# Moving the transposes of the triangular inversion in the delta-rule mixer from the tensor engine to 32×32 block transposes on the vector engine

A Trainium2 kernel in raw Bass, reviewed for correctness before it was run.

## The reference

~~~python
import math
import jax
import jax.numpy as jnp
from jax import lax
import numpy as np
D_MODEL = 1024
BATCH = 1
SEQ = 256
DEPTH = 2
DEC_BATCH = 8
DEC_SEQ = 8
PAST_LEN = 2048
PAGE_SIZE = 128
N_META = 16
GDN_HEADS = 4
GDN_DK = 128
GDN_DV = 128
GDN_QK_W = GDN_HEADS * GDN_DK
GDN_V_W = GDN_HEADS * GDN_DV
GDN_CONV = 4
GDN_CONV_CH = 2 * GDN_QK_W + GDN_V_W
CHUNK = 64
SC_CH = D_MODEL - GDN_V_W
SC_CONV = 3
D_FF = 2816
NORM_EPS = 1e-6
L2_EPS = 1e-6
OFF_Q = 0
OFF_K = OFF_Q + GDN_QK_W
OFF_V = OFF_K + GDN_QK_W
OFF_Z = OFF_V + GDN_V_W
OFF_BETA = OFF_Z + GDN_V_W
OFF_A = OFF_BETA + GDN_HEADS
OFF_B = OFF_A + GDN_HEADS
OFF_C = OFF_B + SC_CH
OFF_H = OFF_C + SC_CH
PROJ_W = OFF_H + SC_CH
kernel_name = "hymba_gdn_shortconv_macaron_step"
def rms_norm(x, gain):
    xf = x.astype(jnp.float32)
    y = xf * lax.rsqrt(jnp.mean(xf * xf, axis=-1, keepdims=True) + NORM_EPS)
    return (y * gain.astype(jnp.float32)).astype(x.dtype)
def l2_normalize(x):
    return x * lax.rsqrt(jnp.sum(x * x, axis=-1, keepdims=True) + L2_EPS)
def causal_dw_conv(x_ext, w):
    width = w.shape[0]
    t = x_ext.shape[1] - width + 1
    out = x_ext[:, 0:t] * w[0]
    for i in range(1, width):
        out = out + x_ext[:, i:i + t] * w[i]
    return out
def swiglu(x, w_gate, w_up, w_down):
    return (jax.nn.silu(x @ w_gate) * (x @ w_up)) @ w_down
def gdn_chunks(q, k, v, beta, g, s0, chunk):
    bsz, t, h, _ = q.shape
    n = t // chunk
    def blocks(a):
        return jnp.moveaxis(a.reshape((bsz, n, chunk) + a.shape[2:]), 3, 1)
    qb, kb, vb, bb, gb = blocks(q), blocks(k), blocks(v), blocks(beta), blocks(g)
    G = jnp.cumsum(gb, axis=-1)
    idx = jnp.arange(chunk)
    strict = idx[:, None] > idx[None, :]
    incl = idx[:, None] >= idx[None, :]
    diff = G[..., :, None] - G[..., None, :]
    d_strict = jnp.exp(jnp.where(strict, diff, -jnp.inf))
    d_incl = jnp.exp(jnp.where(incl, diff, -jnp.inf))
    kk = jnp.einsum('bhnid,bhnjd->bhnij', kb, kb)
    tmat = bb[..., :, None] * kk * d_strict + jnp.eye(chunk, dtype=jnp.float32)
    u = lax.linalg.triangular_solve(tmat, bb[..., None] * vb, left_side=True, lower=True)
    w = lax.linalg.triangular_solve(tmat, (bb * jnp.exp(G))[..., None] * kb, left_side=True, lower=True)
    qk = jnp.einsum('bhnid,bhnjd->bhnij', qb, kb) * d_incl
    q_dec = qb * jnp.exp(G)[..., None]
    k_tail = kb * jnp.exp(G[..., -1:] - G)[..., None]
    e_last = jnp.exp(G[..., -1])
    xs = tuple(jnp.moveaxis(a, 2, 0) for a in (q_dec, k_tail, u, w, qk, e_last))
    def step(s, inp):
        qd, kt, uc, wc, qkc, el = inp
        nv = uc - jnp.einsum('bhlk,bhkv->bhlv', wc, s)
        o = jnp.einsum('bhlk,bhkv->bhlv', qd, s) + jnp.einsum('bhij,bhjv->bhiv', qkc, nv)
        s = el[..., None, None] * s + jnp.einsum('bhlk,bhlv->bhkv', kt, nv)
        return s, o
    s, o = lax.scan(step, s0, xs)
    o = jnp.transpose(o, (1, 0, 3, 2, 4)).reshape(bsz, t, h, o.shape[-1])
    return o, s
def mixer(h, conv_gdn_buf, sconv_buf, s0, segments, w_in, w_out, conv_gdn, conv_sc, a_log, dt_bias, gdn_norm):
    bsz, t, _ = h.shape
    f32 = jnp.float32
    proj = h @ w_in
    qkv = proj[..., OFF_Q:OFF_Z]
    z = proj[..., OFF_Z:OFF_BETA]
    b_raw = proj[..., OFF_BETA:OFF_A]
    a_raw = proj[..., OFF_A:OFF_B]
    gate_b = proj[..., OFF_B:OFF_C]
    gate_c = proj[..., OFF_C:OFF_H]
    h_in = proj[..., OFF_H:PROJ_W]
    qkv_ext = jnp.concatenate([conv_gdn_buf.astype(qkv.dtype), qkv], axis=1)
    new_conv_gdn = qkv_ext[:, qkv_ext.shape[1] - (GDN_CONV - 1):]
    qkv = jax.nn.silu(causal_dw_conv(qkv_ext, conv_gdn)).astype(f32)
    q = l2_normalize(qkv[..., :GDN_QK_W].reshape(bsz, t, GDN_HEADS, GDN_DK)) * (GDN_DK ** -0.5)
    k = l2_normalize(qkv[..., GDN_QK_W:2 * GDN_QK_W].reshape(bsz, t, GDN_HEADS, GDN_DK))
    v = qkv[..., 2 * GDN_QK_W:].reshape(bsz, t, GDN_HEADS, GDN_DV)
    beta = jax.nn.sigmoid(b_raw.astype(f32))
    g = -jnp.exp(a_log.astype(f32)) * jax.nn.softplus(a_raw.astype(f32) + dt_bias.astype(f32))
    s = s0.astype(f32)
    outs = []
    start = 0
    for length, chunk in segments:
        sl = slice(start, start + length)
        o_seg, s = gdn_chunks(q[:, sl], k[:, sl], v[:, sl], beta[:, sl], g[:, sl], s, chunk)
        outs.append(o_seg)
        start += length
    o = jnp.concatenate(outs, axis=1) if len(outs) > 1 else outs[0]
    o = o * lax.rsqrt(jnp.mean(o * o, axis=-1, keepdims=True) + NORM_EPS) * gdn_norm.astype(f32)
    o = o * jax.nn.silu(z.astype(f32).reshape(bsz, t, GDN_HEADS, GDN_DV))
    o = o.reshape(bsz, t, GDN_V_W).astype(h.dtype)
    u = gate_c * h_in
    u_ext = jnp.concatenate([sconv_buf.astype(u.dtype), u], axis=1)
    new_sconv = u_ext[:, u_ext.shape[1] - (SC_CONV - 1):]
    y_sc = gate_b * causal_dw_conv(u_ext, conv_sc)
    out = jnp.concatenate([o, y_sc], axis=-1) @ w_out
    return out, s, new_conv_gdn, new_sconv
def trunk(x, state_gdn, cache_gdn_conv, cache_sconv, segments, w_in, w_out, conv_gdn, conv_sc,
          a_log, dt_bias, gdn_norm, norm_gains, ffn1_gate, ffn1_up, ffn1_down, ffn2_gate, ffn2_up, ffn2_down):
    states, convs, sconvs = [], [], []
    for l in range(DEPTH):
        ng = norm_gains[l]
        x = x + 0.5 * rms_norm(swiglu(rms_norm(x, ng[0]), ffn1_gate[l], ffn1_up[l], ffn1_down[l]), ng[1])
        mix, s, cg, cs = mixer(rms_norm(x, ng[2]), cache_gdn_conv[l], cache_sconv[l], state_gdn[l], segments,
                               w_in[l], w_out[l], conv_gdn[l], conv_sc[l], a_log[l], dt_bias[l], gdn_norm[l])
        x = x + rms_norm(mix, ng[3])
        x = x + 0.5 * rms_norm(swiglu(rms_norm(x, ng[4]), ffn2_gate[l], ffn2_up[l], ffn2_down[l]), ng[5])
        states.append(s)
        convs.append(cg)
        sconvs.append(cs)
    return x, jnp.stack(states), jnp.stack(convs), jnp.stack(sconvs)
def setup_inputs(seed: int = 0) -> dict:
    key = jax.random.key(seed)
    ks = jax.random.split(key, 20)
    nrm = jax.random.normal
    dt = jnp.exp(jax.random.uniform(ks[9], (DEPTH, GDN_HEADS), minval=math.log(1e-3), maxval=math.log(1e-1)))
    return {
        "x_prompt": nrm(ks[0], (BATCH, SEQ, D_MODEL), jnp.float32),
        "x_sample": nrm(ks[1], (DEC_BATCH, DEC_SEQ, D_MODEL), jnp.float32),
        "state_gdn": 0.1 * nrm(ks[2], (DEPTH, DEC_BATCH, GDN_HEADS, GDN_DK, GDN_DV), jnp.float32),
        "cache_gdn_conv": nrm(ks[3], (DEPTH, DEC_BATCH, GDN_CONV - 1, GDN_CONV_CH), jnp.float32),
        "cache_sconv": nrm(ks[4], (DEPTH, DEC_BATCH, SC_CONV - 1, SC_CH), jnp.float32),
        "meta_tokens": nrm(ks[5], (N_META, D_MODEL), jnp.float32),
        "w_in": nrm(ks[6], (DEPTH, D_MODEL, PROJ_W), jnp.float32) * D_MODEL ** -0.5,
        "w_out": nrm(ks[7], (DEPTH, D_MODEL, D_MODEL), jnp.float32) * D_MODEL ** -0.5,
        "conv_gdn": nrm(ks[8], (DEPTH, GDN_CONV, GDN_CONV_CH), jnp.float32) * GDN_CONV ** -0.5,
        "conv_sc": nrm(ks[10], (DEPTH, SC_CONV, SC_CH), jnp.float32) * SC_CONV ** -0.5,
        "a_log": jnp.log(jax.random.uniform(ks[11], (DEPTH, GDN_HEADS), minval=1.0, maxval=16.0)),
        "dt_bias": dt + jnp.log(-jnp.expm1(-dt)),
        "gdn_norm": 1.0 + 0.01 * nrm(ks[12], (DEPTH, GDN_DV), jnp.float32),
        "norm_gains": 1.0 + 0.01 * nrm(ks[13], (DEPTH, 6, D_MODEL), jnp.float32),
        "ffn1_gate": nrm(ks[14], (DEPTH, D_MODEL, D_FF), jnp.float32) * D_MODEL ** -0.5,
        "ffn1_up": nrm(ks[15], (DEPTH, D_MODEL, D_FF), jnp.float32) * D_MODEL ** -0.5,
        "ffn1_down": nrm(ks[16], (DEPTH, D_FF, D_MODEL), jnp.float32) * D_FF ** -0.5,
        "ffn2_gate": nrm(ks[17], (DEPTH, D_MODEL, D_FF), jnp.float32) * D_MODEL ** -0.5,
        "ffn2_up": nrm(ks[18], (DEPTH, D_MODEL, D_FF), jnp.float32) * D_MODEL ** -0.5,
        "ffn2_down": nrm(ks[19], (DEPTH, D_FF, D_MODEL), jnp.float32) * D_FF ** -0.5,
    }
def reference(x_prompt, x_sample, state_gdn, cache_gdn_conv, cache_sconv, meta_tokens, w_in, w_out,
              conv_gdn, conv_sc, a_log, dt_bias, gdn_norm, norm_gains, ffn1_gate, ffn1_up, ffn1_down,
              ffn2_gate, ffn2_up, ffn2_down):
    weights = (w_in, w_out, conv_gdn, conv_sc, a_log, dt_bias, gdn_norm, norm_gains,
               ffn1_gate, ffn1_up, ffn1_down, ffn2_gate, ffn2_up, ffn2_down)
    bsz, seq, _ = x_prompt.shape
    meta = jnp.broadcast_to(meta_tokens.astype(x_prompt.dtype)[None], (bsz, N_META, D_MODEL))
    xp = jnp.concatenate([meta, x_prompt], axis=1)
    zero_state = jnp.zeros((DEPTH, bsz, GDN_HEADS, GDN_DK, GDN_DV), jnp.float32)
    zero_conv = jnp.zeros((DEPTH, bsz, GDN_CONV - 1, GDN_CONV_CH), x_prompt.dtype)
    zero_sconv = jnp.zeros((DEPTH, bsz, SC_CONV - 1, SC_CH), x_prompt.dtype)
    yp, state_p, conv_p, sconv_p = trunk(xp, zero_state, zero_conv, zero_sconv,
                                         ((N_META, N_META), (seq, CHUNK)), *weights)
    dec_seq = x_sample.shape[1]
    ys, state_s, conv_s, sconv_s = trunk(x_sample, state_gdn, cache_gdn_conv, cache_sconv,
                                         ((dec_seq, dec_seq),), *weights)
    y_prompt = yp[:, N_META:]
    return (y_prompt, ys, state_p.astype(state_gdn.dtype), conv_p, sconv_p,
            state_s.astype(state_gdn.dtype), conv_s, sconv_s)
_drawn_inputs = setup_inputs
def setup_inputs(seed=0):
    import zlib
    import numpy as np
    out = dict(_drawn_inputs(seed))
    spreads = {}
    factors = {}
    for name, (base, spread) in spreads.items():
        noise = np.random.default_rng([zlib.crc32(name.encode()), seed]).standard_normal(out[name].shape)
        drawn = base * np.exp(spread * noise) if base else spread * noise
        out[name] = jnp.asarray(drawn.astype(out[name].dtype))
    for name, factor in factors.items():
        out[name] = (out[name] * factor).astype(out[name].dtype)
    return out
~~~

## The kernel before

This version passed the check below.

Parts that the change does not touch are left out, as marked.

~~~python
import itertools
from contextlib import ExitStack
import numpy as np
import concourse.bass as bass
from concourse import mybir
F32 = mybir.dt.float32
F32R = mybir.dt.float32r
ALU = mybir.AluOpType
ACT = mybir.ActivationFunctionType
P = 128
DEPTH = 2
D_MODEL = 1024
KT = D_MODEL // P
HEADS = 4
N_PROMPT, N_META = 256, 16
SEQS, SEQ_T = 8, 8
N_SAMPLE = SEQS * SEQ_T
T = N_PROMPT + N_SAMPLE + N_META
TT = 3
TP = TT * P
C_TILE = 2
META_AT = N_SAMPLE
D_FF = 2816
FT = D_FF // P
DH = FT // 2
QKV_T = 12
GW, SW = 4, 3
EPS = 1e-6
BARRED = -1e4
G_HIST, S_HIST = GW - 1, SW - 1
G_SEQ0, S_SEQ0 = G_HIST + N_META + N_PROMPT, S_HIST + N_META + N_PROMPT
G_STEP, S_STEP = G_HIST + SEQ_T, S_HIST + SEQ_T
G_LEN, S_LEN = G_SEQ0 + SEQS * G_STEP, S_SEQ0 + SEQS * S_STEP
N_UP, N_DOWN, N_IN, N_OUT = FT, 2 * KT, 14, 4
A_LEN, D_LEN = 2 * KT * P, DH * P
AT_UP = (0, N_UP + N_DOWN + N_IN + N_OUT)
AT_DOWN = (N_UP, N_UP + N_DOWN + N_IN + N_OUT + N_UP)
AT_IN = N_UP + N_DOWN
AT_OUT = AT_IN + N_IN
CHUNKS = 2 * (N_UP + N_DOWN) + N_IN + N_OUT
FIRST_CHUNK = (AT_UP[0], AT_IN, AT_UP[1])
LAST_CHUNK = (AT_IN - 1, AT_UP[1] - 1, CHUNKS - 1)
SLOTS = 3
OUT_BANK = [2, 0, 1, 3]
PR_UP = (0, N_UP + N_DOWN + 2 * N_IN + 2 * N_OUT)
PR_DOWN = (N_UP, PR_UP[1] + N_UP)
PR_IN = N_UP + N_DOWN
PR_OUT = PR_IN + 2 * N_IN
PRODUCTS = 2 * (N_UP + N_DOWN) + 2 * N_IN + 2 * N_OUT
C_GAIN, C_CG, C_CS, C_GN = 0, 48, 96, 108
N_PAR = 109
MASKS = ["ident", "ones", "incl_full", "incl_seq", "same_seq", "pair",
         "lv2", "lv4", "lv8", "lv8_meta", "lv16", "lv32", "lv64", "pick",
         "bar_full", "bar_seq"]
PICK_AT = 2 * HEADS - 1
LEVELS = {0: [2, 4, 8, 16, 32, 64], 1: [2, 4, 8, 16, 32, 64], 2: [2, 4, 8]}
ORDER = [2, 0, 1]
PARTS = 3
PART_KT = [(0, 3), (3, 6), (6, KT)]
LAG = 2
PER_SLOT = 2
NO_PRODUCTS = ("unit", "o_inv", "o_low", "spread", "mirror")
READ_AT, OUT_AT = 38, 49
TILES = [("qkv", n) for n in range(6)] + [("z", 0), ("qkv", 6), ("qkv", 7), ("z", 1), ("qkv", 8), ("z", 2), ("qkv", 9), ("z", 3),
                                         ("qkv", 10), ("qkv", 11)] + [("b", n) for n in range(4)]
for n in range(4):
    TILES += [("c", n), ("h", n)]
TILE_OF = {tile: i for i, tile in enumerate(TILES)}
HALVED = {c for c in range(CHUNKS) if not any(at <= c < at + N_DOWN for at in AT_DOWN)}
PIECE = list(itertools.accumulate([2 if c in HALVED else 1 for c in range(CHUNKS)], initial=0))
def end_of_chunk(c):
# ... lines 72 to 77 left out
    return D_LEN if any(at <= c < at + N_DOWN for at in AT_DOWN) else A_LEN
def delta_stages():
    after = {("kst",): [(("vt", C_TILE), LAG)]}
    for n, t in enumerate(ORDER):
        levels = LEVELS[t]
        after["vt", t] = []
        after["unit", t] = []
        after["nt", t] = [(("unit", t), 1)]
        for m in levels:
            after["x", t, m] = [(("nt", t) if m == 2 else ("y", t, m // 2), LAG)]
            if m < levels[-1]:
                after["y", t, m] = [(("x", t, m), LAG)]
                after["mirror", t, m] = [(("y", t, m), LAG)]
            else:
                after["yt", t, m] = [(("x", t, m), LAG)]
            if m > 2:
                after["yt" if m == levels[-1] else "y", t, m].append((("mirror", t, m // 2), LAG))
        after["kt", t] = [(("x", t, levels[-1]), 1)]
        if n > 0:
            after["ks", t] = [(("st", ORDER[n - 1]), LAG), (("vt", t), LAG)]
        read = ("ks", t) if n > 0 else ("kst",)
        after["nv", t] = [(("yt", t, levels[-1]), LAG), (read, LAG), (("vt", t), LAG)]
        after["o", t] = [(("nv", t), LAG), (("kt", t), LAG)]
        after["st", t] = [(("o", t), 0), (("kt", t), LAG)]
        after["o_cols", t] = [(("o", t), LAG)]
        after["o_inv", t] = [(("o_cols", t), LAG)]
        after["rob", t] = [(("o_inv", t), 1)]
        after["o_low", t] = [(("rob", t), 1)]
    after["st", C_TILE] = [(("nv", C_TILE), LAG), (("kt", C_TILE), LAG)]
    pairs = [(h, half) for h in range(HEADS) for half in range(2)]
    for k, (h, half) in enumerate(pairs):
        after["spread", h, half] = [(("o", C_TILE), LAG)]
        after["sn", h, half] = [(("spread", h, half), 1)]
        if k > 0:
            after["spread", h, half].append((("spread", *pairs[k - 1]), 1))
            after["sn", h, half].append((("sn", *pairs[k - 1]), 1))
        if k > 1:
            after["spread", h, half].append((("sn", *pairs[k - 2]), 1))
    return after
def mixer_steps():
# ... lines 118 to 195 left out
    for now in range(end):
        i, p = first + now // PARTS, now % PARTS
        steps.append(("part", i, p))
        if p == PARTS - 1:
            steps.append(("evac", i))
        fillers = fill(now)
        steps += sum(fillers[:1], []) + slot_work[now] + sum(fillers[1:], [])
    now, tail = end, [("finish",)]
    while left:
        assert now < end + 20
        steps += sum(fill(now), [])
        if tail:
            steps.append(tail.pop())
        now += 1
    steps += tail + [("out_o", 0), ("out_o", 1), ("out_o", 2), ("out", 0), ("out", 1), ("out_o", 3)]
    return steps + [("out", m) for m in range(2, KT)]
EVACUATED_BY = {
    "gate_rows": "dve", "cum": "act", "gb": "act", "qk": "dve", "kk": "dve", "vt": "act", "nt": "act", "x": "dve", "y": "dve",
    "mirror": "act", "yt": "dve", "kt": "act", "kst": "dve", "nv": "dve", "ks": "dve", "o": "act", "st": "dve", "rob": "dve",
    "sn": "dve",
}
def delta_groups():
    order, left_psum, n = [], {}, {"dve": 0, "act": 0}
    for step in mixer_steps():
        if step[0] in EVACUATED_BY and step != ("o", C_TILE):
            order.append(step)
            engine = EVACUATED_BY[step[0]]
            left_psum[step] = (engine, n[engine])
# ... lines 224 to 237 left out
def decoder_trunk(nc, io):
    ctx = ExitStack()
    with ctx:
# ... lines 241 to 257 left out
        X = sb("X", [P, KT, T])
        XH = sb("XH", [P, KT, TP], F32R)
        XL = sb("XL", [P, KT, TP], F32R)
        raw_at = [region(A_LEN * 4) for i in range(SLOTS)]
        RAW = [place(f"RAW{i}", [P, A_LEN], F32, raw_at[i]) for i in range(SLOTS)]
        WL = [place(f"WL{i}", [P, A_LEN], F32R, raw_at[i]) for i in range(SLOTS)]
        WH = [sb(f"WH{i}", [P, A_LEN], F32R) for i in range(SLOTS)]
# ... lines 265 to 267 left out
        SEQ_S = sb("SEQ_S", [P, SEQS, HEADS, P])
        PR_S = sb("PR_S", [P, HEADS, P])
        PAR_ALL = sb("PAR_ALL", [P, DEPTH, N_PAR])
        HALF_G = sb("HALF_G", [P, DEPTH, 2, KT])
        EPSC = sb("EPSC", [P, 2])
        HIST_G = sb("HIST_G", [P, DEPTH, QKV_T, SEQS, G_HIST])
        HIST_S = sb("HIST_S", [P, DEPTH, 4, SEQS, S_HIST])
        GATE_P = sb("GATE_P", [P, DEPTH, 2, HEADS])
        MK = sb("MK", [P, len(MASKS), P])
        IND = sb("IND", [P, SEQS + 1])
        RB = sb("RB", [P, T])
# ... lines 279 to 281 left out
        SQX = [SQX0, SQX1]
        assert xm_end <= sq_end - (TP - T) * 4
        SQY = [sb(f"SQY{i}", [P, TP]) for i in range(2)]
        ACCX = sb("ACCX", [P, TP])
        TMP = [sb(f"TMP{i}", [P, T]) for i in range(2)]
        RC = sb("RC", [P, 4, TT])
        NEW_G = sb("NEW_G", [P, QKV_T, 1 + SEQS, G_HIST])
        NEW_S = sb("NEW_S", [P, 4, 1 + SEQS, S_HIST])
        TOK = sb("TOK", [P, 16, TT, HEADS])
        B8 = sb("B8", [P, TT, 2 * HEADS])
        NEG_A = sb("NEG_A", [P, DEPTH, HEADS])
        SEQ_EL = sb("SEQ_EL", [P, HEADS, SEQS + 1])
        SEQ_GB = sb("SEQ_GB", [P, HEADS, SEQS + 1])
        SSQ = sb("SSQ", [P, TT, 2 * HEADS])
# ... lines 296 to 309 left out
        GR, UR, SG, HF = [GR0, GR1], [UR0, UR1], [SG0, SG1], [HF0, HF1]
        (VS, CV0, CV1, RB2), at = stack(g_at, ("VS", [P, TT, HEADS, P], F32), ("CV0", [P, G_LEN], F32),
                                   ("CV1", [P, G_LEN], F32), ("RB2", [P, T], F32))
        CV = [CV0, CV1]
# ... lines 314 to 320 left out
        XB = {0: XM0[:, :, :], 1: XM1[:, :, :], 2: EGB[:, :, :]}
        NVP, KTL = DA, NI
        PS = ctx.enter_context(nc.psum_tensor("PS", [P, 8, 512], F32))
        GROUP_ORDER, LEFT_PSUM, N_EVAC = delta_groups()
        GROUP_INDEX = {name: n for n, name in enumerate(GROUP_ORDER)}
        def sig(name, per, by=1):
            return Signal(ctx.enter_context(nc.semaphore(name)), per, by)
        def sem(name):
            return ctx.enter_context(nc.semaphore(name))
# ... lines 330 to 353 left out
        o_hi, o_lo = sig("o_hi", TT), sig("o_lo", TT)
        q_decayed = sig("q_decayed", TT)
        seq_read, seq_keys, seq_out = sig("seq_read", 1), sig("seq_keys", 1), sig("seq_out", 1)
        new_hist, qk_hist = sig("new_hist", 2), sig("qk_hist", 1)
        key_norm, seq_copied = sig("key_norm", 1), sig("seq_copied", 1)
        small = sig("small", 1 + TT)
        to_act, to_dve = sig("to_act", 3 + TT), sig("to_dve", 1 + TT)
        gate_g = sig("gate_g", 1)
        dd_raw, dd_exp = sig("dd_raw", TT), sig("dd_exp", TT)
        pair_set = sig("pair_set", TT)
        filled = sig("filled", len(GROUP_ORDER))
        evac = {"dve": sig("evac_dve", N_EVAC["dve"]), "act": sig("evac_act", N_EVAC["act"])}
        kst_zero = sig("kst_zero", 1)
        seq_spread = sig("seq_spread", 2 * HEADS)
        o_inv, o_full = sig("o_inv", TT), sig("o_full", TT)
        states_out, hist_out = sig("states_out", 2, 16), sig("hist_out", 2, 16)
        out_sem = sem("out_sem")
        chain_dve, chain_act = sem("chain_dve"), sem("chain_act")
        def mask(name, width=P):
            return MK[:, MASKS.index(name), 0:width]
        def heads_of(ap):
            return ap.unsqueeze(1).to_broadcast([P, HEADS, P])
        def per_head(tok):
            return tok.unsqueeze(2).to_broadcast([P, HEADS, P])
        def incl(t):
            return mask("incl_seq" if t == C_TILE else "incl_full")
        def barred(t):
            return mask("bar_seq" if t == C_TILE else "bar_full")
        def bank(i):
            return PS[:, i, :]
        def heads_bank(name):
            return PS[:, 5 + GROUP_INDEX[name] % 3, :].rearrange("p (h n) -> p h n", h=HEADS)
        def blocks(ap, m, parity):
            if len(ap.shape) == 2:
                return ap.rearrange("p (b two m) -> p b two m", two=2, m=m)[:, :, parity, :]
            return ap.rearrange("p h (b two m) -> p h b two m", two=2, m=m)[:, :, :, parity, :]
        GATE_ROWS = PS[0:2 * HEADS, 5 + GROUP_INDEX["gate_rows",] % 3, 0:T]
        SQ_ROWS = PS[0:2 * HEADS, 4, P:P + T]
        P8 = PS[:, 4, 0:24].rearrange("p (t c) -> p t c", t=TT)
        CUM = PS[:, 5 + GROUP_INDEX["cum",] % 3, :]
        GCOL = CUM[:, 24:36].rearrange("p (t h) -> p t h", t=TT)
        GLAST = CUM[:, 36:48].rearrange("p (t h) -> p t h", t=TT)
        SEQ_GL = CUM[:, 48:84].rearrange("p (h s) -> p h s", h=HEADS)
        QK_COLS = PS[:, 4, 24:48].rearrange("p (t c) -> p t c", t=TT)
        O_COLS = PS[:, 4, 48:60].rearrange("p (t h) -> p t h", t=TT)
        Y_COLS, X_COLS = PS[:, 7, 400:400 + TT], PS[:, 6, 400:400 + TT]
        Y_ROWS, X_ROWS = PS[:, 7, 0:TP], PS[:, 6, 0:TP]
# ... lines 401 to 420 left out
        STEPS = mixer_steps()
        SEQ_G = SEQ_GB[:, :, :]
        SEQ_READ = PS[:, 3, :].rearrange("p (h n) -> p h n", h=HEADS)
        READ_QK = PS[:, 3, :].rearrange("p (h two n) -> p h two n", h=HEADS, two=2)
        NTH = {step: sum(other[0] == step[0] for other in STEPS[:n]) for n, step in enumerate(STEPS)}
        SEQ_NAMES = [name for name in GROUP_ORDER if name[0] == "sn"]
        SEQ_BUF = [EGB, KST]
        SILUS = [TILES[step[1]] for step in STEPS if step[0] == "silu"]
# ... lines 429 to 448 left out
        def hidden(buf, c, n):
            return buf[:, c, 0:n]
        def seqs(ap):
            return ap.rearrange("p (s t) -> p s t", s=SEQS)
        @block.sync
        def _(sp):
# ... lines 455 to 503 left out
            for g in range(KT // 2):
                sp.wait_ge(y_done.sem, y_done.at(g))
                own = slice(2 * g, 2 * g + 2)
                sp.dma_start(io["y"][:, own, :], X[:, own, 0:N_PROMPT + N_SAMPLE]).then_inc(out_sem, 16)
            sp.wait_ge(out_sem, 16 * KT // 2)
        @block.gpsimd
        def _(pool):
# ... lines 511 to 516 left out
            for layer in range(DEPTH):
# ... lines 518 to 530 left out
                for step in STEPS:
# ... lines 532 to 543 left out
                    elif what == "evac" and TILES[t][0] == "h":
# ... lines 545 to 548 left out
                        if n == 3:
                            ins.then_inc(new_hist.sem, 1)
                            pool.wait_ge(new_hist.sem, new_hist.at(1, layer))
                            pool.dma_start(io["new_s"][layer], NEW_S[:, :, :, :]).then_inc(hist_out.sem, 16)
                pool.wait_ge(evac["dve"].sem, evac["dve"].at(LEFT_PSUM["st", 1][1], layer))
                pool.dma_start(io["state_p"][layer], PR_S[:, :, :]).then_inc(states_out.sem, 16)
                pool.wait_ge(evac["dve"].sem, evac["dve"].at(LEFT_PSUM[SEQ_NAMES[-1]][1], layer))
# ... lines 556 to 559 left out
        def _(act):
            ch = Chain(act, chain_act)
            def split_high(layer, c, half):
# ... lines 563 to 565 left out
                act.wait_ge(*landed(layer, c, half))
                act.activation(WH[slot][:, cols], RAW[slot][:, cols], ACT.Copy).then_inc(split_hi.sem, 1)
            def split_ahead(layer, c):
                nxt = ahead(layer, c, 2)
                for half in halves(nxt[1]):
                    split_high(*nxt, half)
            def x_high(layer, j, m):
# ... lines 573 to 577 left out
                else:
                    act.wait_ge(x_new.sem, x_new.at((j - 1) * KT + m, layer))
                act.activation(XH[:, m, 0:T], X[:, m, :], ACT.Copy, scale=gain(layer, j, 0, m)).then_inc(x_hi.sem, 1)
            def x_square(layer, j, m):
                act.activation(SQ8[:, m, :], X[:, m, :], ACT.Square).then_inc(x_sq.sem, 1)
# ... lines 583 to 596 left out
            def out_tile(layer, j, m, b, n, done, ps, acc_value):
# ... lines 598 to 601 left out
                scale = gain(layer, j, 1, m) if (layer, j) == (DEPTH - 1, 2) else 1.0
                act.activation(hidden(Y, m, n), ps[:, 0:n], ACT.Copy, scale=scale).then_inc(y_copied.sem, 1)
            def boundary(layer, j):
                second = ahead(layer, LAST_CHUNK[j], 2)
# ... lines 606 to 611 left out
            def ffn(layer, s):
                j, n = 2 * s, tokens(2 * layer + s)
                act.preload_act_table(ACT.Silu)
                def up_tile(c, k):
                    act.wait_ge(gate_scaled.sem, gate_scaled.at(s * FT + c, layer))
                    act.activation(SG[k][:, 0:n], GR[k][:, 0:n], ACT.Silu).then_inc(silu_done.sem, 1)
                    act.wait_ge(h_full.sem, h_full.at(s * FT + c, layer))
                    act.activation(hidden(HH, c, n), HF[k][:, 0:n], ACT.Copy).then_inc(h_hi.sem, 1)
                for c in range(N_UP):
                    if c == 0:
# ... lines 622 to 664 left out
            def evacuated(ins):
                ins.then_inc(evac["act"].sem, 1)
            def group(name, layer):
                act.wait_ge(filled.sem, filled.at(GROUP_INDEX[name], layer))
                return heads_bank(name)
# ... lines 670 to 674 left out
            def mixer(layer):
                act.preload_act_table(ACT.Exp)
                for step in STEPS:
# ... lines 678 to 689 left out
                    elif what == "gate_cols":
# ... lines 691 to 696 left out
                        act.activation(T3, T2, ACT.Ln, bias=1.0).then_inc(to_dve.sem, 1)
                    elif what == "cum":
                        act.wait_ge(filled.sem, filled.at(GROUP_INDEX[step], layer))
                        act.wait_ge(to_act.sem, to_act.at(1, layer))
                        act.activation(EG, GCOL, ACT.Exp)
                        act.activation(KTS, T2, ACT.Exp)
                        act.activation(EL, GLAST, ACT.Exp)
                        evacuated(act.activation(SEQ_EL[:, :, :], SEQ_GL, ACT.Exp))
                    elif what == "key_norms":
                        act.wait_ge(to_act.sem, to_act.at(2, layer))
                        act.activation(NK, SSQ[:, :, HEADS:], ACT.Sqrt).then_inc(key_norm.sem, 1)
                    elif what == "gb":
                        act.wait_ge(dd_raw.sem, dd_raw.at(NTH[step], layer))
                        act.activation(DA[:, t, :, :], DA[:, t, :, :], ACT.Exp).then_inc(dd_exp.sem, 1)
                        evacuated(act.activation(QKM[:, t, :, :], heads_bank(step), ACT.Exp))
                    elif what == "nt":
                        evacuated(act.activation(NI[:, t, :, :], group(step, layer), ACT.Copy))
                    elif what == "mirror":
                        evacuated(act.activation(MI[:, step[1], :, :], group(step, layer), ACT.Copy))
                    elif what == "vt":
                        act.wait_ge(key_norm.sem, key_norm.at(0, layer))
                        scaled_copy(VS[:, t, :, :], step, layer, NK[:, t, :])
                    elif what == "kt":
                        act.wait_ge(evac["act"].sem, evac["act"].at(LEFT_PSUM["cum",][1], layer))
                        scaled_copy(KTL[:, t, :, :], step, layer, KTS[:, t, :])
                    elif what == "read" and t == HEADS - 1:
                        act.wait_ge(seq_read.sem, seq_read.at(0, layer))
                        act.wait_ge(kst_zero.sem, kst_zero.at(0, layer))
                        act.activation(KST[:, :, 0:N_SAMPLE], READ_QK[:, :, 1, :], ACT.Copy).then_inc(seq_keys.sem, 1)
                    elif what == "o" and t == C_TILE:
                        act.wait_ge(seq_out.sem, seq_out.at(0, layer))
                        act.activation(kT(tcols(t)), SEQ_READ, ACT.Copy)
                        act.activation(vT(tcols(t)), SEQ_READ, ACT.Square).then_inc(seq_copied.sem, 1)
                    elif what == "o":
                        act.activation(kT(tcols(t)), group(step, layer), ACT.Copy)
                        evacuated(act.activation(vT(tcols(t)), heads_bank(step), ACT.Square))
                    elif what == "o_cols":
                        act.wait_ge(to_act.sem, to_act.at(3 + NTH[step], layer))
                        act.activation(T1[:, t, :], T0[:, t, :], ACT.Sqrt).then_inc(to_dve.sem, 1)
                    elif what == "rob":
                        act.wait_ge(o_full.sem, o_full.at(NTH[step], layer))
                        cols = slice(t * P, min((t + 1) * P, T))
                        act.activation(OH[:, :, cols], kT(cols), ACT.Copy).then_inc(o_hi.sem, 1)
                    elif what == "finish":
                        tap0_of(layer, 2 * N_IN - 1)
                        split_ahead(layer, AT_OUT - 1)
                        act.wait_ge(mix_y.sem, mix_y.at(3, layer))
                        act.wait_ge(products.sem, products.at(PR_IN + 2 * N_IN - 1, layer))
                        act.activation(XH[:, HEADS:KT, 0:T], BY[:, :, :], ACT.Copy).then_inc(mix_hi.sem, 1)
                    elif what == "out":
                        m = t
# ... lines 748 to 771 left out
            for layer in range(DEPTH):
                ffn(layer, 0)
                act.wait_ge(w8_in.sem, w8_in.at(0, layer))
                if layer > 0:
                    act.wait_ge(small.sem, small.at(0, layer - 1))
                act.activation(W8H[:, :], W8R[:, :], ACT.Copy).then_inc(w8_hi.sem, 1)
                boundary(layer, 0)
                mixer(layer)
# ... lines 780 to 784 left out
        def _(dve):
# ... lines 786 to 822 left out
            def boundary(layer, j):
# ... lines 824 to 838 left out
                if nxt[0] == DEPTH:
                    for g in range(KT // 2):
# ... lines 841 to 843 left out
                        ch.step(dve.tensor_tensor(Y[:, own, 0:n], Y[:, own, 0:n], row, ALU.mult))
                        dve.tensor_tensor(X[:, own, 0:n], X[:, own, 0:n], Y[:, own, 0:n], ALU.add).then_inc(y_done.sem, 1)
                    return
                scaled(0)
# ... lines 848 to 883 left out
            def convolve(layer, i):
# ... lines 885 to 900 left out
                if kind == "h":
# ... lines 902 to 905 left out
                    dve.tensor_tensor(seqs(by[:, N_PROMPT:N_PROMPT + N_SAMPLE]), seqs(by[:, N_PROMPT:N_PROMPT + N_SAMPLE]),
                                      seqs(CV[k][:, S_SEQ0:S_SEQ0 + SEQS * S_STEP])[:, :, 0:SEQ_T],
                                      ALU.mult).then_inc(mix_y.sem, 1)
            def spread(dst, hist, seq0, step, ps, by):
                dve.tensor_tensor(dst[:, hist:hist + N_META], ps[:, N_PROMPT + N_SAMPLE:T],
                                  by[:, N_PROMPT + N_SAMPLE:T], ALU.mult)
# ... lines 912 to 914 left out
            def projected(layer, i):
# ... lines 916 to 930 left out
                ins.then_inc(proj_read.sem, 1)
            def group(name, layer):
                dve.wait_ge(filled.sem, filled.at(GROUP_INDEX[name], layer))
                return heads_bank(name)
            def evacuated(ins):
                ins.then_inc(evac["dve"].sem, 1)
            def own(name, layer):
                dve.wait_ge(evac["dve"].sem, evac["dve"].at(LEFT_PSUM[name][1], layer))
            def act_group(name, layer):
                dve.wait_ge(evac["act"].sem, evac["act"].at(LEFT_PSUM[name][1], layer))
            def mixer(layer):
                for step in STEPS:
# ... lines 943 to 996 left out
                    elif what == "qk":
                        group(step, layer)
                        act_group(("gb", t), layer)
                        dve.tensor_tensor(qT(tcols(t)), qT(tcols(t)), QKM[:, t, :, :], ALU.mult).then_inc(q_decayed.sem, 1)
                        dve.wait_ge(q_decayed.sem, q_decayed.at(NTH[step], layer))
                        dve.wait_ge(dd_exp.sem, dd_exp.at(NTH[step], layer))
                        evacuated(dve.tensor_tensor(QKM[:, t, :, :], group(step, layer), DA[:, t, :, :], ALU.mult))
                    elif what == "kk":
                        own(("qk", t), layer)
                        kk = group(step, layer)
                        for h in range(HEADS):
                            ins = dve.scalar_tensor_tensor(DA[:, t, h, :], kk[:, h, :], CK[:, t, h:h + 1], DA[:, t, h, :],
                                                           ALU.mult, ALU.mult)
                        evacuated(ins)
                    elif what == "unit":
                        if NTH[step] == 0:
                            dve.wait_ge(qk_hist.sem, qk_hist.at(0, layer))
                        own(("kk", t), layer)
                        ch.step(dve.tensor_tensor(MI[:, t, :, :], DA[:, t, :, :], heads_of(mask("pair")), ALU.mult))
                        dve.tensor_tensor(MI[:, t, :, :], heads_of(mask("ident")), MI[:, t, :, :],
                                          ALU.subtract).then_inc(pair_set.sem, 1)
                    elif what == "x":
                        _, t, m = step
                        group(step, layer)
                        name = "lv8_meta" if t == C_TILE and m == 8 else f"lv{m}"
                        evacuated(dve.tensor_tensor(XB[t], heads_bank(step), heads_of(mask(name)), ALU.mult))
                    elif what == "y":
                        _, t, m = step
                        even = blocks(NI[:, t, :, :], m, 0)
                        evacuated(dve.tensor_tensor(even, even, blocks(group(step, layer), m, 0), ALU.subtract))
                    elif what == "yt":
                        _, t, m = step
                        odd = blocks(MI[:, t, :, :], m, 1)
                        evacuated(dve.tensor_tensor(odd, odd, blocks(group(step, layer), m, 1), ALU.subtract))
                    elif what in ("kst", "ks"):
                        t = C_TILE if what == "kst" else t
                        act_group(("vt", t), layer)
                        ks = group(step, layer)
                        for h in range(HEADS):
                            ins = dve.scalar_tensor_tensor(VS[:, t, h, :], ks[:, h, :], NEG_EG[:, t, h:h + 1], VS[:, t, h, :],
                                                           ALU.mult, ALU.add)
                        evacuated(ins)
# ... lines 1039 to 1051 left out
                    elif what == "spread":
# ... lines 1053 to 1057 left out
                        if NTH[step] >= 2:
                            dve.wait_ge(filled.sem, filled.at(GROUP_INDEX[SEQ_NAMES[NTH[step] - 2]], layer))
                        dve.tensor_tensor(buf[0:N_SAMPLE, :, :], per_seq, which, ALU.mult).then_inc(seq_spread.sem, 1)
                    elif what == "sn":
# ... lines 1062 to 1068 left out
                    elif what == "o_cols":
                        dve.wait_ge(small.sem, small.at(1 + NTH[step], layer))
                        dve.scalar_tensor_tensor(T0[:, t, :], O_COLS[:, t, :], 1.0 / P, WQ[:, t, :],
                                                 ALU.mult, ALU.add).then_inc(to_act.sem, 1)
                    elif what == "o_inv":
                        dve.wait_ge(to_dve.sem, to_dve.at(1 + NTH[step], layer))
                        dve.reciprocal(RO[:, t, :], T1[:, t, :]).then_inc(o_inv.sem, 1)
                    elif what == "rob":
                        cols = slice(t * P, min((t + 1) * P, T))
# ... lines 1078 to 1089 left out
                    elif what == "o_low":
                        cols = slice(t * P, min((t + 1) * P, T))
                        dve.wait_ge(o_hi.sem, o_hi.at(NTH[step], layer))
                        dve.tensor_tensor(OL[:, :, cols], kT(cols), OH[:, :, cols].bitcast(F32),
                                          ALU.subtract).then_inc(o_lo.sem, 1)
# ... lines 1095 to 1137 left out
        def _(pe):
# ... lines 1139 to 1258 left out
            def bank_free(name, layer):
# ... lines 1260 to 1262 left out
                if index == 2:
                    pe.wait_ge(proj_read.sem, proj_read.at(4, layer))
            def per_head_products(name, layer, lhsT, rhs, transpose=False):
                bank_free(name, layer)
                out = heads_bank(name)
                for h in range(HEADS):
                    if transpose:
                        ins = pe.transpose(out[:, h, :], lhsT(h), mask("ident"))
                    else:
                        ins = pe.matmul(out[:, h, :], lhsT(h), rhs(h), start=True, stop=True)
                ins.then_inc(filled.sem, 1)
            def o_half(layer, m, first, last):
                for kt in range(HEADS):
                    three(PS[:, OUT_BANK[m % 4], 0:T], *block_of(layer, AT_OUT + m // 2, (m % 2) * KT + kt), OH[:, kt, 0:T], OL[:, kt, 0:T],
                          first and kt == 0, last and kt == HEADS - 1)
            def mixer(layer):
                if layer == 0:
                    pe.wait_ge(in_masks, 32)
                for step in STEPS:
                    what, t = step[0], step[-1]
                    if what == "entry":
                        entry(layer, 1, AT_IN, T, True)
                    elif what == "part":
                        _, i, part = step
                        first, end = PART_KT[part]
                        if part == 0:
# ... lines 1289 to 1322 left out
                    elif what == "cum":
                        pe.wait_ge(gate_g.sem, gate_g.at(0, layer))
                        bank_free(step, layer)
                        pe.matmul(GCOL[:, C_TILE, :], incl(C_TILE), G[:, C_TILE, :], start=True, stop=True)
                        pe.matmul(GLAST[:, C_TILE, :], mask("same_seq"), G[:, C_TILE, :], start=True, stop=True)
                        pe.matmul(GCOL[:, 0:C_TILE, :], incl(0), G[:, 0:C_TILE, :], start=True, stop=True)
                        pe.matmul(GLAST[:, 0:C_TILE, :], mask("ones"), G[:, 0:C_TILE, :], start=True, stop=True)
                        ins = pe.matmul(SEQ_GL, mask("ones"), SEQ_G, start=True, stop=True)
                        ins.then_inc(filled.sem, 1)
                    elif what == "gb":
                        per_head_products(step, layer, lambda h: G[:, t, h:h + 1].to_broadcast([P, P]),
                                          lambda h: incl(t))
                    elif what == "qk":
                        pe.wait_ge(act_out.sem, silu_of("qkv", 2 * HEADS - 1, layer))
                        per_head_products(step, layer, lambda h: kT(tcols(t))[:, h, :], lambda h: qT(tcols(t))[:, h, :])
                    elif what == "kk":
                        per_head_products(step, layer, lambda h: kT(tcols(t))[:, h, :], lambda h: kT(tcols(t))[:, h, :])
                    elif what == "vt":
                        pe.wait_ge(act_out.sem, silu_of("qkv", QKV_T - 1, layer))
                        per_head_products(step, layer, lambda h: vT(tcols(t))[:, h, :], None, transpose=True)
                    elif what == "nt":
                        pe.wait_ge(pair_set.sem, pair_set.at(NTH["unit", t], layer))
                        per_head_products(step, layer, lambda h: MI[:, t, h, :], None, transpose=True)
                    elif what == "x":
                        _, t, m = step
                        evacuated(("nt", t) if m == 2 else ("y", t, m // 2), layer)
                        per_head_products(step, layer, lambda h: DA[:, t, h, :], lambda h: NI[:, t, h, :])
                    elif what == "mirror":
                        evacuated(("y", *step[1:]), layer)
                        t = step[1]
                        per_head_products(step, layer, lambda h: NI[:, t, h, :], None, transpose=True)
                    elif what == "y":
                        evacuated(("x", *step[1:]), layer)
                        t = step[1]
                        if step[2] > 2:
                            evacuated(("mirror", t, step[2] // 2), layer)
                        per_head_products(step, layer, lambda h: MI[:, t, h, :], lambda h: XB[t][:, h, :])
                    elif what == "yt":
                        evacuated(("x", *step[1:]), layer)
                        t = step[1]
                        evacuated(("mirror", t, step[2] // 2), layer)
                        per_head_products(step, layer, lambda h: XB[t][:, h, :], lambda h: MI[:, t, h, :])
                    elif what == "kt":
                        per_head_products(step, layer, lambda h: kT(tcols(t))[:, h, :], None, transpose=True)
                    elif what == "read":
                        h = t
                        if h == 0:
                            pe.wait_ge(states_in.sem, states_in.at(0, layer))
                            pe.wait_ge(proj_read.sem, proj_read.at(3, layer))
                            pe.wait_ge(q_decayed.sem, q_decayed.at(ORDER.index(C_TILE), layer))
                        for s in range(SEQS):
                            own = slice(s * SEQ_T, (s + 1) * SEQ_T)
                            cols = slice(N_PROMPT + s * SEQ_T, N_PROMPT + (s + 1) * SEQ_T)
                            ins = pe.matmul(READ_QK[:, h, :, own], SEQ_S[:, s, h, :], QKV[:, h:2 * HEADS:HEADS, cols],
                                            start=(h == 0 and s == 0), stop=(h == HEADS - 1 and s == SEQS - 1))
                        if h == HEADS - 1:
# ... lines 1379 to 1416 left out
                    elif what == "sn":
                        _, h, half = step
                        evacuated(("kt", C_TILE), layer)
                        pe.wait_ge(seq_spread.sem, seq_spread.at(NTH[step], layer))
                        bank_free(step, layer)
                        pe.matmul(heads_bank(step), KTL[0:N_SAMPLE, C_TILE, h, :], SEQ_BUF[NTH[step] % 2][0:N_SAMPLE, :, :],
                                  start=True, stop=True).then_inc(filled.sem, 1)
                    elif what == "o_cols":
                        if t == C_TILE:
                            pe.wait_ge(seq_copied.sem, seq_copied.at(0, layer))
                        else:
                            evacuated(("o", t), layer)
                        pe.wait_ge(to_act.sem, to_act.at(2 + NTH[step], layer))
                        for h in range(HEADS):
                            ins = pe.matmul(O_COLS[:, t, h:h + 1], vT(tcols(t))[:, h, :], mask("ones", 1),
                                            start=True, stop=True)
                        ins.then_inc(small.sem, 1)
                    elif what == "rob":
                        pe.wait_ge(o_inv.sem, o_inv.at(NTH["o_inv", t], layer))
                        per_head_products(step, layer, lambda h: RO[:, t, h:h + 1].to_broadcast([P, P]),
                                          lambda h: mask("ident"))
# ... lines 1438 to 1491 left out
def layout(a):
    L = DEPTH
# ... lines 1494 to 1524 left out
OUTS = {
# ... lines 1526 to 1528 left out
def kernel(**inputs):
# ... lines 1530 to 1533 left out
    for name, a in layout({k: np.asarray(v) for k, v in inputs.items()}).items():
        arrays[f"in_{name}"] = np.ascontiguousarray(a)
        io[name] = nc.dram_tensor(f"in_{name}", a.shape, F32, kind="ExternalInput").ap()
    for name, shape in OUTS.items():
        io[name] = nc.dram_tensor(f"out_{name}", shape, F32, kind="ExternalOutput").ap()
# ... lines 1539 to 1548 left out
~~~

## The change

The inversion of each 128-token triangular matrix keeps the partial inverse `NI` and its transpose `MI`. Until now each refresh took a PE transpose into a PSUM bank and an ACT copy out. While the partial inverse is block diagonal with blocks of at most 32, a VectorE block transpose of the whole tile gives the same result. At level 32 only the two off-diagonal 32×32 squares per head need to be turned. The change drops 15 PSUM groups per layer, takes load off PE and ACT, and orders the new work with the signals `turned` and `mirrored`.

~~~diff
--- before.py
+++ after.py
@@ -58,9 +58,10 @@
 PARTS = 3
 PART_KT = [(0, 3), (3, 6), (6, KT)]
 LAG = 2
 PER_SLOT = 2
-NO_PRODUCTS = ("unit", "o_inv", "o_low", "spread", "mirror")
+NO_PRODUCTS = ("unit", "nt", "o_inv", "o_low", "spread", "mirror")
+SQUARE = 32
 READ_AT, OUT_AT = 38, 49
 TILES = [("qkv", n) for n in range(6)] + [("z", 0), ("qkv", 6), ("qkv", 7), ("z", 1), ("qkv", 8), ("z", 2), ("qkv", 9), ("z", 3),
                                          ("qkv", 10), ("qkv", 11)] + [("b", n) for n in range(4)]
 for n in range(4):
@@ -83,16 +84,16 @@
         after["vt", t] = []
         after["unit", t] = []
         after["nt", t] = [(("unit", t), 1)]
         for m in levels:
-            after["x", t, m] = [(("nt", t) if m == 2 else ("y", t, m // 2), LAG)]
+            after["x", t, m] = [(("nt", t), 1) if m == 2 else (("y", t, m // 2), LAG)]
             if m < levels[-1]:
                 after["y", t, m] = [(("x", t, m), LAG)]
-                after["mirror", t, m] = [(("y", t, m), LAG)]
+                after["mirror", t, m] = [(("y", t, m), 1)]
             else:
                 after["yt", t, m] = [(("x", t, m), LAG)]
             if m > 2:
-                after["yt" if m == levels[-1] else "y", t, m].append((("mirror", t, m // 2), LAG))
+                after["yt" if m == levels[-1] else "y", t, m].append((("mirror", t, m // 2), 1))
         after["kt", t] = [(("x", t, levels[-1]), 1)]
         if n > 0:
             after["ks", t] = [(("st", ORDER[n - 1]), LAG), (("vt", t), LAG)]
         read = ("ks", t) if n > 0 else ("kst",)
@@ -209,10 +210,10 @@
         now += 1
     steps += tail + [("out_o", 0), ("out_o", 1), ("out_o", 2), ("out", 0), ("out", 1), ("out_o", 3)]
     return steps + [("out", m) for m in range(2, KT)]
 EVACUATED_BY = {
-    "gate_rows": "dve", "cum": "act", "gb": "act", "qk": "dve", "kk": "dve", "vt": "act", "nt": "act", "x": "dve", "y": "dve",
-    "mirror": "act", "yt": "dve", "kt": "act", "kst": "dve", "nv": "dve", "ks": "dve", "o": "act", "st": "dve", "rob": "dve",
+    "gate_rows": "dve", "cum": "act", "gb": "act", "qk": "dve", "kk": "dve", "vt": "act", "x": "dve", "y": "dve",
+    "yt": "dve", "kt": "act", "kst": "dve", "nv": "dve", "ks": "dve", "o": "act", "st": "dve", "rob": "dve",
     "sn": "dve",
 }
 def delta_groups():
     order, left_psum, n = [], {}, {"dve": 0, "act": 0}
@@ -359,9 +360,10 @@
         small = sig("small", 1 + TT)
         to_act, to_dve = sig("to_act", 3 + TT), sig("to_dve", 1 + TT)
         gate_g = sig("gate_g", 1)
         dd_raw, dd_exp = sig("dd_raw", TT), sig("dd_exp", TT)
-        pair_set = sig("pair_set", TT)
+        pair_set, turned = sig("pair_set", TT), sig("turned", TT)
+        mirrored = sig("mirrored", sum(len(levels) - 1 for levels in LEVELS.values()))
         filled = sig("filled", len(GROUP_ORDER))
         evac = {"dve": sig("evac_dve", N_EVAC["dve"]), "act": sig("evac_act", N_EVAC["act"])}
         kst_zero = sig("kst_zero", 1)
         seq_spread = sig("seq_spread", 2 * HEADS)
@@ -382,8 +384,10 @@
         def bank(i):
             return PS[:, i, :]
         def heads_bank(name):
             return PS[:, 5 + GROUP_INDEX[name] % 3, :].rearrange("p (h n) -> p h n", h=HEADS)
+        def flat(ap):
+            return ap.rearrange("p h n -> p (h n)")
         def blocks(ap, m, parity):
             if len(ap.shape) == 2:
                 return ap.rearrange("p (b two m) -> p b two m", two=2, m=m)[:, :, parity, :]
             return ap.rearrange("p h (b two m) -> p h b two m", two=2, m=m)[:, :, :, parity, :]
@@ -708,12 +712,8 @@
                     elif what == "gb":
                         act.wait_ge(dd_raw.sem, dd_raw.at(NTH[step], layer))
                         act.activation(DA[:, t, :, :], DA[:, t, :, :], ACT.Exp).then_inc(dd_exp.sem, 1)
                         evacuated(act.activation(QKM[:, t, :, :], heads_bank(step), ACT.Exp))
-                    elif what == "nt":
-                        evacuated(act.activation(NI[:, t, :, :], group(step, layer), ACT.Copy))
-                    elif what == "mirror":
-                        evacuated(act.activation(MI[:, step[1], :, :], group(step, layer), ACT.Copy))
                     elif what == "vt":
                         act.wait_ge(key_norm.sem, key_norm.at(0, layer))
                         scaled_copy(VS[:, t, :, :], step, layer, NK[:, t, :])
                     elif what == "kt":
@@ -1014,8 +1014,21 @@
                         own(("kk", t), layer)
                         ch.step(dve.tensor_tensor(MI[:, t, :, :], DA[:, t, :, :], heads_of(mask("pair")), ALU.mult))
                         dve.tensor_tensor(MI[:, t, :, :], heads_of(mask("ident")), MI[:, t, :, :],
                                           ALU.subtract).then_inc(pair_set.sem, 1)
+                    elif what == "nt":
+                        dve.wait_ge(pair_set.sem, pair_set.at(NTH["unit", t], layer))
+                        dve.transpose(flat(NI[:, t, :, :]), flat(MI[:, t, :, :])).then_inc(turned.sem, 1)
+                    elif what == "mirror":
+                        _, t, m = step
+                        own(("y", t, m), layer)
+                        if m < SQUARE:
+                            ins = dve.transpose(flat(MI[:, t, :, :]), flat(NI[:, t, :, :]))
+                        else:
+                            for low in range(0, P, 2 * SQUARE):
+                                top, bottom = slice(low, low + SQUARE), slice(low + SQUARE, low + 2 * SQUARE)
+                                ins = dve.transpose(MI[top, t, :, bottom], NI[bottom, t, :, top])
+                        ins.then_inc(mirrored.sem, 1)
                     elif what == "x":
                         _, t, m = step
                         group(step, layer)
                         name = "lv8_meta" if t == C_TILE and m == 8 else f"lv{m}"
@@ -1275,8 +1288,10 @@
                 for kt in range(HEADS):
                     three(PS[:, OUT_BANK[m % 4], 0:T], *block_of(layer, AT_OUT + m // 2, (m % 2) * KT + kt), OH[:, kt, 0:T], OL[:, kt, 0:T],
                           first and kt == 0, last and kt == HEADS - 1)
             def mixer(layer):
+                def mirror_made(t, m):
+                    pe.wait_ge(mirrored.sem, mirrored.at(NTH["mirror", t, m], layer))
                 if layer == 0:
                     pe.wait_ge(in_masks, 32)
                 for step in STEPS:
                     what, t = step[0], step[-1]
@@ -1339,29 +1354,25 @@
                         per_head_products(step, layer, lambda h: kT(tcols(t))[:, h, :], lambda h: kT(tcols(t))[:, h, :])
                     elif what == "vt":
                         pe.wait_ge(act_out.sem, silu_of("qkv", QKV_T - 1, layer))
                         per_head_products(step, layer, lambda h: vT(tcols(t))[:, h, :], None, transpose=True)
-                    elif what == "nt":
-                        pe.wait_ge(pair_set.sem, pair_set.at(NTH["unit", t], layer))
-                        per_head_products(step, layer, lambda h: MI[:, t, h, :], None, transpose=True)
                     elif what == "x":
                         _, t, m = step
-                        evacuated(("nt", t) if m == 2 else ("y", t, m // 2), layer)
+                        if m == 2:
+                            pe.wait_ge(turned.sem, turned.at(NTH["nt", t], layer))
+                        else:
+                            evacuated(("y", t, m // 2), layer)
                         per_head_products(step, layer, lambda h: DA[:, t, h, :], lambda h: NI[:, t, h, :])
-                    elif what == "mirror":
-                        evacuated(("y", *step[1:]), layer)
-                        t = step[1]
-                        per_head_products(step, layer, lambda h: NI[:, t, h, :], None, transpose=True)
                     elif what == "y":
                         evacuated(("x", *step[1:]), layer)
                         t = step[1]
                         if step[2] > 2:
-                            evacuated(("mirror", t, step[2] // 2), layer)
+                            mirror_made(t, step[2] // 2)
                         per_head_products(step, layer, lambda h: MI[:, t, h, :], lambda h: XB[t][:, h, :])
                     elif what == "yt":
                         evacuated(("x", *step[1:]), layer)
                         t = step[1]
-                        evacuated(("mirror", t, step[2] // 2), layer)
+                        mirror_made(t, step[2] // 2)
                         per_head_products(step, layer, lambda h: XB[t][:, h, :], lambda h: MI[:, t, h, :])
                     elif what == "kt":
                         per_head_products(step, layer, lambda h: kT(tcols(t))[:, h, :], None, transpose=True)
                     elif what == "read":
~~~

## The check

The check is the build for the chip, then a run in the instruction-level simulator with its race detector on. The run must end, and the outputs must be finite and agree with the reference within bounds. The ways it can end:

A. it passes
B. a data race: two accesses to the same memory (SBUF, PSUM or DRAM) that nothing orders, a PSUM bank conflict among them
C. a semaphore race: a wait that different increments can meet, or an increment or clear that is not ordered with a wait and can change what the wait sees
D. deadlock or hang: instructions wait on each other for ever, whether the build finds the cycle, the simulator stops, or the run times out
E. NaN or inf turns up in an output or on the way
F. wrong values: finite, but they differ from the reference by more than the check allows
G. a read of memory that was never written or still holds another tile's data, or an access out of bounds
H. the build refuses the kernel: no space, an operand or instruction that the hardware rules do not allow, or a check of the builder such as low-precision accumulation
I. the chip stops the program with an error

## The review, before the run

**Algebra.** `DA` holds the upper triangle, with source tokens on partitions. `MI = ident - DA*pair` is upper and `NI` is lower. After level m the blocks have size 2m.
- For m ≤ 16 all nonzeros lie in diagonal 32×32 blocks. The in-place block transpose described by the Trainium skill's VectorE page therefore equals the full transpose.
- At m = 32, `y` changes only `NI[bottom, top]`. Writing its transpose to `MI[top, bottom]` is right, because the diagonal squares date from m = 16.
- The tile `C_TILE` stops at blocks of 16. The algebra is safe.

**Counts.** `mirrored` has 5+5+2 = 12 increments per layer, which matches `sum(len(levels) - 1 ...)`. `turned` has 3. Each mirror at m = 32 increments once, on the second of its two transposes. `NTH` numbers the steps in the order DVE runs them. Removing 3+12 groups leaves the group count unchanged modulo 3. Every new wait names an earlier step, so no cycle appears.

**`nt`.** DVE waits for its own `pair_set` before reading `MI`. PE's `x` at m = 2 waits for `turned`, which carries `pair_set` and `kk` with it. The previous layer's PE reads of `KTL` (the same memory as `NI`) precede this layer's `kk` fill, which DVE has waited for. Safe.

**`MI`.** PE's `y` at level m reads it. The mirror then waits `own(("y", t, m), layer)`, and that evacuation followed the PE fill. The next reader waits in `mirror_made`. Safe.

**`NI`.** The mirror's read of `NI` is now a DVE access. The next `y` evacuation is ordered behind it through `mirror_made`. The other later writer is ACT: `NVP, KTL = DA, NI`, and the step `kt` does `scaled_copy(KTL[:, t, :, :], ...)`. This place deserves the least trust.

ACT's `kt` branch waits for the `cum` evacuation and for the PE fill of `kt`. PE's `kt` has no explicit wait and calls only `bank_free`; with three rotating banks that should mean the evacuation of the group three earlier. PE's last `x` waits for the evacuation of `("y", t, m // 2)`, which DVE signals before it runs the mirror. Only `yt` waits for the mirror, and the stage table puts `kt` one slot after `x` while `yt` needs two.

Numbers for t = 0, with tile 1 one step behind:

| Slot | Steps (group index) |
|---|---|
| s−2 | `y(0,32)` (j), `x(1,32)` (j+1) |
| s−1 | `mirror(0,32)` on DVE |
| s | `x(0,64)` (j+2), `y(1,32)` (j+3) |
| s+1 | `kt(0)` (j+4) |

`bank_free` for `kt(0)` covers groups up to j+1, all evacuated before the mirror in DVE order. If tiles 0 and 1 run in step, or alternate by one slot, the last group covered still precedes the mirror.

Only denser slots would put a DVE evacuation issued after the mirror at or before index c−3, where c is the index of `kt`. Late in the inversion the `vt` steps should be done.

The old code had this ordering for free. PE read `NI` for the mirror and reached `kt` later in its own order. Now ACT may overwrite `NI[:, t]` while no explicit wait orders it after the DVE transpose. Timing probably favours the transpose, but a race detector asks for an ordering. A wait on `mirrored` before ACT's `kt` write would close it.

**Operands.** The m = 32 transposes pass `[32, 4, 32]` patterns, while the other calls are flattened to two dimensions. Partitions start at multiples of 32. The builder may object to the third dimension; nothing visible settles it.

**Numerics.** The transposes only move fp32 data, and no new rounding appears.

Chances: A 0.27, B 0.55, C 0.01, D 0.02, E 0.01, F 0.03, G 0.01, H 0.09, I 0.01.

Forecast: B

## The result

The version failed with a data race.

~~~text
RaceCondition: Single-core race (core 0)
WRITE(NI_96) without proper synchronization with prior op READ(NI_96) which is DVE instruction #418, but this WRITE is only synchronized with DVE instructions through #417.
Prior Instruction I-3440 : DVE StreamTranspose wait:S[evac_dve]>=37 out=[dt.float32@MI_97_set+544:[[1536, 32], [128, 4], [1, 32]]] in=[dt.float32@NI_96_set+49664:[[1536, 32], [128, 4], [1, 32]]] 
Current Instruction I-1361 : ACT Activation wait:S[filled]>=51 out=[dt.float32@NI_96_set+512:[[1536, 128], [1, 128]]] in=[dt.float32@PS_set+3584:[[4096, 128], [1, 128]], 0, dt.float32@TOK_88_set+64:[[192, 128], [1, 1]], 0] func=ActivationFunctionType.Copy 
~~~

## The repair

A later version passed the same check. Against the failing version:

~~~diff
--- before.py
+++ after.py
@@ -712,18 +712,19 @@
                     elif what == "gb":
                         act.wait_ge(dd_raw.sem, dd_raw.at(NTH[step], layer))
                         act.activation(DA[:, t, :, :], DA[:, t, :, :], ACT.Exp).then_inc(dd_exp.sem, 1)
                         evacuated(act.activation(QKM[:, t, :, :], heads_bank(step), ACT.Exp))
                     elif what == "vt":
                         act.wait_ge(key_norm.sem, key_norm.at(0, layer))
                         scaled_copy(VS[:, t, :, :], step, layer, NK[:, t, :])
                     elif what == "kt":
                         act.wait_ge(evac["act"].sem, evac["act"].at(LEFT_PSUM["cum",][1], layer))
+                        act.wait_ge(mirrored.sem, mirrored.at(NTH["mirror", t, LEVELS[t][-2]], layer))
                         scaled_copy(KTL[:, t, :, :], step, layer, KTS[:, t, :])
                     elif what == "read" and t == HEADS - 1:
                         act.wait_ge(seq_read.sem, seq_read.at(0, layer))
                         act.wait_ge(kst_zero.sem, kst_zero.at(0, layer))
                         act.activation(KST[:, :, 0:N_SAMPLE], READ_QK[:, :, 1, :], ACT.Copy).then_inc(seq_keys.sem, 1)
                     elif what == "o" and t == C_TILE:
                         act.wait_ge(seq_out.sem, seq_out.at(0, layer))
                         act.activation(kT(tcols(t)), SEQ_READ, ACT.Copy)
                         act.activation(vT(tcols(t)), SEQ_READ, ACT.Square).then_inc(seq_copied.sem, 1)
~~~

## Why

**The fault.** The change moved the mirror's read of `NI[:, t]` from PE to DVE, while PE's last `x` still reads it on PE, and the ACT write that later reuses this memory gained no order with the new reader. The memory is shared by name: `NVP, KTL = DA, NI`. The `kt` step overwrites `NI` with `scaled_copy(KTL[:, t, :, :], step, layer, KTS[:, t, :])`. The new reader is `ins = dve.transpose(MI[top, t, :, bottom], NI[bottom, t, :, top])`.

**Reading the message.** `NI` has 3·4·128 = 1536 elements per partition, which is the step in both patterns.
- The read starts at 49664 = 32·1536 + 512, which is partition 32, tile 1, column 0. Its output starts at 544 = 512 + 32 in `MI`. That is `mirror` of tile 1 at m = 32, the transpose with `low` = 0.
- The write starts at 512, which is tile 1, head 0, all 128 partitions and columns. Its scale at `TOK` offset 64 = 5·12 + 4 is again tile 1, head 0.
- Its source starts at 3584 = 7·512, which is bank 7. `S[filled]>=51` fits group index 50 of layer 0, since 5 + 50 % 3 = 7. So this is the `kt` evacuation of tile 1.

The two overlap in partitions 32 to 63, head 0, columns 0 to 31.

**Why nothing ordered them.** ACT's `kt` waits for the evacuation of `cum`, which is early, and for the PE product of `kt`.
- PE's last `x` of tile 1 waits `evacuated(("y", t, m // 2), layer)`. DVE signals that before the mirror; the mirror itself waits for the same `y`, at `S[evac_dve]>=37`.
- PE's `kt` adds only `bank_free`, inside `per_head_products`.
- `mirror_made` is called only in `y` and `yt`, and the stage table ties `kt` to the last `x` with a gap of 1, not to `yt`.

So ACT's knowledge of DVE ends before the mirror. The tool says exactly this: synchronized through #417, while the read is #418.

In the version before, `mirror` was a PE transpose evacuated by ACT. PE read `NI` in its own program order before `kt`, and ACT then waited on `filled`. When the reader changed engine, that implicit order went with it.

**The repair.** One line was added, `act.wait_ge(mirrored.sem, mirrored.at(NTH["mirror", t, LEVELS[t][-2]], layer))`, and it does all the work. `LEVELS[t][-2]` is 32 for tiles 0 and 1 and 4 for tile 2. That names the last mirror of the tile, after which no DVE step shown reads `NI[:, t]`. `mirrored` is raised on the last transpose of the step, and the reported `low` = 0 transpose comes earlier in the same DVE queue.

The later version passed. The overwriting engine now waits for the reader to finish, so the line removes the hazard and does not merely quiet the detector. The three-dimensional 32×32 transposes, `turned` and the changed stage gaps were left alone and passed with it.

**Not settled.** The message names tile 1 only. Whether the `kt` writes of tiles 0 and 2 were ordered by chance through `bank_free` depends on schedule lines left out. Which DVE instruction #417 is, the `y` evacuation or a later one, is not shown either.

## On a chip

The missing order is real on a chip: the Trainium skill's "Trainium Architecture — The Big Picture" says that engines run in parallel and that unsynchronised access to the same memory is a hazard. If ACT's copy came first, the mirror would carry scaled keys into `MI` and `yt` would use them, giving finite wrong values. How often ACT would win that timing is not shown by any run.

## The review in hindsight

The forecast and the place were both right. The deciding step was following what ACT's `kt` actually knows about DVE: "PE's last `x` waits for the evacuation of `("y", t, m // 2)`, which DVE signals before it runs the mirror. Only `yt` waits for the mirror". The alias `NVP, KTL = DA, NI` made that matter, and the proposed wait on `mirrored` is the repair.

The slot table was worked for tile 0, while the report concerns tile 1. The table rested on a guessed interleaving, because the scheduling lines are left out. It illustrated the gap but did not establish which tile would be caught.

The doubt about the third dimension of the m = 32 transposes came to nothing: the kernel reached the race detector with them, and the repaired version keeps them.

## What to carry to other kernels

When a step moves from one engine to another, list every buffer it reads as well as what it writes, and find the next writer of each, aliases included. The old engine's program order may have been the only thing keeping that writer back. Giving the moved step a new signal for the consumers of its result does not by itself protect its input: the engine that next overwrites the input must also be ordered after that read. A wait on a producer that precedes the moved reader proves nothing about the reader.
